# A change to a kernel

A Trainium2 kernel in Tile for eight cores. Each change is traced through the code before it is run; then its result is given, and at the end why.

## The inputs

From the reference program:

~~~python
D_MODEL = 2048
BATCH = 1
SEQ = 256
DEPTH = 1
NSA_HEADS = 8
NSA_GROUPS = 2
NSA_HPG = NSA_HEADS // NSA_GROUPS
NSA_HD = 128
CMP_LEN = 32
CMP_STRIDE = 16
CMP_HID = 256
SLC_LEN = 64
SLC_TOPK = 16
WINDOW = 512
Q_BLOCK = 128
ML_HEADS = 4
ML_DQK = 128
ML_DV = 256
ML_CHUNK = 64
ML_CONV = 4
D_FF = 5632
FFN_CONV = 3
ALPHA = (2 * DEPTH) ** 0.25
BETA = (8 * DEPTH) ** -0.25
LN_EPS = 1e-5
NEG_INF = -1e30
IN_SIZES = (NSA_HEADS * NSA_HD, 3 * 2 * NSA_GROUPS * NSA_HD, 3 * NSA_HEADS,
            2 * ML_HEADS * ML_DQK, ML_HEADS * ML_DV, 2 * ML_HEADS, ML_HEADS * ML_DV, 2 * D_MODEL)
IN_COLS = (NSA_HEADS * NSA_HD + 3 * 2 * NSA_GROUPS * NSA_HD + 3 * NSA_HEADS
           + 2 * ML_HEADS * ML_DQK + ML_HEADS * ML_DV + 2 * ML_HEADS + ML_HEADS * ML_DV + 2 * D_MODEL)
kernel_name = "nsa_mlstm_convffn_hybrid"
_drawn_inputs = setup_float32
def setup_float32(seed: int = 0) -> dict:
    key = jax.random.key(0)
    ks = jax.random.split(key, 24)
    def nrm(k, shape, scale):
        return jax.random.normal(k, shape, jnp.float32) * scale
    d = D_MODEL
    ml_qk_w = 2 * ML_HEADS * ML_DQK
    f_bias = jnp.linspace(3.0, 6.0, ML_HEADS)[None, :] + nrm(ks[9], (DEPTH, ML_HEADS), 0.1)
    i_bias = nrm(ks[10], (DEPTH, ML_HEADS), 0.1)
    return {
        "x": nrm(ks[0], (BATCH, SEQ, d), 1.0),
        "c": nrm(ks[1], (BATCH, d), 1.0),
        "w_ada": nrm(ks[2], (DEPTH, d, 6 * d), d ** -0.5),
        "b_ada": nrm(ks[3], (DEPTH, 6 * d), 0.01),
        "w_in": nrm(ks[4], (DEPTH, d, IN_COLS), d ** -0.5),
        "cmp_pe": nrm(ks[5], (DEPTH, 2, CMP_LEN, NSA_HD), 0.02),
        "cmp_w1": nrm(ks[6], (DEPTH, 2, CMP_LEN * NSA_HD, CMP_HID), (CMP_LEN * NSA_HD) ** -0.5),
        "cmp_w2": nrm(ks[7], (DEPTH, 2, CMP_HID, NSA_HD), CMP_HID ** -0.5),
        "ml_conv_w": nrm(ks[8], (DEPTH, ML_CONV, ml_qk_w), ML_CONV ** -0.5),
        "ml_conv_b": nrm(ks[11], (DEPTH, ml_qk_w), 0.01),
        "ml_gate_b": jnp.concatenate([i_bias, f_bias], axis=-1),
        "ml_norm_g": 1.0 + nrm(ks[12], (DEPTH, ML_HEADS * ML_DV), 0.02),
        "w_br_nsa": nrm(ks[13], (DEPTH, NSA_HEADS * NSA_HD, d), (NSA_HEADS * NSA_HD) ** -0.5),
        "w_br_ml": nrm(ks[14], (DEPTH, ML_HEADS * ML_DV, d), (ML_HEADS * ML_DV) ** -0.5),
        "w_o": nrm(ks[15], (DEPTH, d, d), BETA * d ** -0.5),
        "w_up": nrm(ks[16], (DEPTH, d, 2 * D_FF), d ** -0.5),
        "ffn_conv_w": nrm(ks[17], (DEPTH, FFN_CONV, D_FF), FFN_CONV ** -0.5),
        "ffn_conv_b": nrm(ks[18], (DEPTH, D_FF), 0.01),
        "w_down": nrm(ks[19], (DEPTH, D_FF, d), BETA * D_FF ** -0.5),
        "ln_g": 1.0 + nrm(ks[20], (DEPTH, 2, d), 0.02),
        "ln_b": nrm(ks[21], (DEPTH, 2, d), 0.01),
    }
def setup_float32(seed=0):
    import zlib
    import numpy as np
    out = dict(_drawn_inputs(seed))
    spreads = {}
    factors = {'b_ada': 6.782,
     'cmp_pe': 198.59,
     'ml_conv_b': 23.334,
     'ml_norm_g': 92.963,
     'ffn_conv_b': 22.893,
     'ln_b': 3.865}
    for name, (base, spread) in spreads.items():
        noise = np.random.default_rng([zlib.crc32(name.encode()), seed]).standard_normal(out[name].shape)
        drawn = base * np.exp(spread * noise) if base else spread * noise
        out[name] = __import__('jax').numpy.asarray(drawn.astype(out[name].dtype))
    for name, factor in factors.items():
        out[name] = (out[name] * factor).astype(out[name].dtype)
    return out
def setup_inputs():
    return {k: jnp.asarray(v).astype(jnp.bfloat16) for k, v in setup_float32(0).items()}
~~~

## The kernel

This version passes the check below.

~~~python
import numpy as np
from concourse import mybir, bass
F32 = mybir.dt.float32
BF = mybir.dt.bfloat16
ACT = mybir.ActivationFunctionType
OP = mybir.AluOpType
AX = mybir.AxisListType
EIGHT = ("core_a", "core_b", "hbm")
ALPHA = float(2 ** 0.25)
SCALE = float(128 ** -0.5)
EPS = 1e-5
NEG = -1e30
GROUPS = [list(range(8))]
def input_shard_spec():
    return {
        "cmp_w1": (None, "core_a", ("core_b", "hbm"), None),
        "cmp_pe": (None, "core_a", ("core_b", "hbm"), None),
        "ml_conv_w": (None, None, ("core_b", "hbm")),
        "ml_conv_b": (None, ("core_b", "hbm")),
        "w_br_nsa": (None, None, EIGHT),
        "w_br_ml": (None, None, EIGHT),
        "w_o": (None, EIGHT, None),
        "ffn_conv_w": (None, None, EIGHT),
        "ffn_conv_b": (None, EIGHT),
        "w_down": (None, EIGHT, None),
    }
def _core_table():
    out = np.zeros((8, 128, 804), np.float32)
    part = np.arange(128)
    tok_in = part % 32
    keys = np.arange(256)
    blocks = np.arange(15)
    for r in range(8):
        tok = 32 * r + tok_in
        out[r, :, 0:256] = np.where(keys[None] <= tok[:, None], 0.0, NEG)
        valid = (16 * blocks + 31)[None] <= tok[:, None]
        out[r, :, 256:271] = np.where(valid, 0.0, NEG)
        out[r, :, 272:287] = valid
        out[r, :, 288:544] = keys[None] == tok[:, None]
        for half in range(2):
            src = half * 128 + part
            out[r, :, 544 + 128 * half:672 + 128 * half] = src[:, None] == tok[None]
        flag = 1.0 if r >= 4 else 0.0
        out[r, :, 800] = flag
        out[r, :, 801] = 1.0 - flag
        out[r, :, 802] = 1.0 - 2.0 * flag
    return out.reshape(8 * 128, 804)
def _static_f32():
    out = np.zeros((128, 388), np.float32)
    p = np.arange(128)
    out[:, 0:128] = (p[:, None] % 16 == p[None] % 16) / 8.0
    out[:, 128:256] = np.eye(128)
    out[:, 256:260] = p[:, None] // 32 == np.arange(4)[None]
    out[0:4, 260:388] = np.arange(4)[:, None] == p[None] // 32
    return out
def _static_bf16():
    out = np.zeros((128, 1392), np.float32)
    p = np.arange(128)
    out[:, 0:128] = np.eye(128)
    wide = np.zeros((128, 240), np.float32)
    wide[p, 112 + p % 16] = 0.5
    out[:, 128:368] = wide
    row = np.arange(64)
    for m in range(8):
        out[0:64, 368 + 128 * m:496 + 128 * m] = row[:, None] == 8 * (p[None] // 16) + m
    return out
def kernel(tc, ins, outs):
    import contextlib
    import ml_dtypes
    nc = tc.nc
    out = outs[0]
    tbl_core = nc.inline_tensor(_core_table().astype(ml_dtypes.bfloat16), name="tblcore")
    tbl_f32 = nc.inline_tensor(_static_f32(), name="tblfull")
    tbl_bf = nc.inline_tensor(_static_bf16().astype(ml_dtypes.bfloat16), name="tblhalf")
    with contextlib.ExitStack() as stack:
        P = stack.enter_context(tc.sbuf_pool(name="main", bufs=1))
        BIG = stack.enter_context(tc.sbuf_pool(name="big", bufs=1))
        PS = stack.enter_context(tc.psum_pool(name="ps", bufs=8))
        def sb(shape, dt, name, **kw):
            return P.tile(shape, dt, name=name, **kw)
        def ps(shape, name, dt=F32):
            return PS.tile(shape, dt, name=name, tag="bank")
        pid = nc.sync.partition_id()
        spid = nc.scalar.partition_id()
        gpid = nc.gpsimd.partition_id()
        vpid = nc.vector.partition_id()
        mod1_all = sb([128, 8, 4], F32, "mod1_all")
        a_all = sb([128, 8, 2, 256], BF, "a_all")
        b_all = sb([128, 8, 2, 256], BF, "b_all")
        c_all = sb([128, 8, 2, 32], BF, "c_all")
        h_all = sb([128, 8, 60], F32, "h_all")
        yn_all = sb([128, 8, 8, 32], BF, "yn_all")
        ym_all = sb([128, 8, 8, 32], BF, "ym_all")
        mod2_all = sb([64, 128], BF, "mod2_all")
        a_flat = a_all[:].rearrange("p r g t -> p (r g t)")
        b_flat = b_all[:].rearrange("p r g t -> p (r g t)")
        r1_all = [a_flat[:, 2048 * t:2048 * t + 2048] for t in range(2)]
        r2_all = r1_all
        h2_all = b_flat.rearrange("p (t r k q) -> p t r k q", t=2, r=8, k=16)
        fin_all = [b_flat[:, 2048 * t:2048 * t + 2048].rearrange("p (r f) -> p r f", r=8) for t in range(2)]
        shared = [mod1_all, a_all, b_all, c_all, h_all, yn_all, ym_all, mod2_all]
        cc = stack.enter_context(tc.collective(
            replica_groups=GROUPS, shared_outs=[t[:] for t in shared], sems=24))
        sems = iter(cc.sems)
        def share(dst, src, **pattern):
            sem = next(sems)
            inc = cc.remote_dma_broadcast_einops(dst, src, remote_sem=sem, **pattern)
            trig = cc.last_trigger
            cc.wait_inc(sem, inc, acquire=[dst])
            return trig
        def dep(a, b):
            tc.add_manual_dep(a.ins, b.ins.name, mybir.DependencyInfo(mybir.DependencyClass.Sync, mybir.DependencyReason.DATA),
                              reason="hold bulk loads behind an exchange")
        bulk = []
        def ld(dst, src, after=None, **kw):
            ins_ = nc.sync.dma_start(out=dst, in_=src, **kw)
            if after is not None:
                dep(ins_, after)
            elif len(bulk) >= 3:
                dep(ins_, bulk[-3])
            bulk.append(ins_)
        mhalf = sb([128, 1], F32, "mhalf")
        nc.gpsimd.memset(mhalf[:], -0.5)
        cw = ins["ffn_conv_w"][0]
        cb = ins["ffn_conv_b"][0]
        c_sb = sb([16, 128], BF, "c_sb")
        nc.scalar.dma_start(out=c_sb[:], in_=ins["c"][0].rearrange("(k p) -> k p", p=128))
        ca = sb([20, 128], BF, "ca")
        for j in range(2):
            nc.scalar.dma_start(out=ca[16 + 2 * j:18 + 2 * j, :],
                                in_=ins["b_ada"][0].rearrange("(s c) -> s c", s=6)[j, bass.ds(spid * 256, 256)].rearrange("(h p) -> h p", p=128))
        cst = sb([128, 1392], BF, "cst")
        nc.scalar.dma_start(out=cst[:, 0:368], in_=tbl_bf[:, 0:368])
        flag_bf = sb([128, 4], BF, "flag_bf")
        nc.scalar.dma_start(out=flag_bf[:], in_=tbl_core[bass.ds(spid * 128, 128), 800:804])
        ident = cst[:, 0:128]
        pick = cst[:, 128:368]
        rows = sb([26, 128], BF, "rows")
        rowl = sb([32, 128], BF, "rowl")
        nc.gpsimd.memset(rowl[:], 0.0)
        cw = ins["ffn_conv_w"][0]
        cb = ins["ffn_conv_b"][0]
        nc.scalar.dma_start(out=rows[0:8, :], in_=ins["ml_conv_w"][0].rearrange("j (b p) -> (j b) p", p=128))
        nc.scalar.dma_start(out=rows[8:10, :], in_=ins["ml_conv_b"][0].rearrange("(b p) -> b p", p=128))
        nc.gpsimd.dma_start(out=rows[10:18, :], in_=ins["cmp_pe"][0, 0])
        nc.gpsimd.dma_start(out=rows[18:26, :], in_=ins["ml_norm_g"][0].rearrange("(k p) -> k p", p=128))
        xh = [P.tile([128, 2048], BF, name=f"xh{t}", tag=f"xh{t}") for t in range(2)]
        x_sb = [P.tile([128, 2048], BF, name=f"x_sb{t}", tag=f"part{t}") for t in range(2)]
        xr = ins["x"][0].rearrange("(t p) d -> p t d", p=128)
        for t in range(2):
            ld(x_sb[t][:], xr[:, t, :])
        ada = ins["w_ada"][0].rearrange("(k p) (s c) -> p k s c", p=128, s=6)
        ada1 = [BIG.tile([128, 16, 256], BF, name=f"ada1_{s}", offset=s * 8192) for s in range(2)]
        for s in range(2):
            for h in range(2):
                ld(ada1[s][:, 8 * h:8 * h + 8, :], ada[:, 8 * h:8 * h + 8, s, bass.ds(pid * 256, 256)])
        w_in = ins["w_in"][0].rearrange("(k p) c -> p k c", p=128)
        def unit(off, name, offset, after=None):
            w = BIG.tile([128, 16, 256], BF, name=name, offset=offset)
            for h in range(2):
                ld(w[:, 8 * h:8 * h + 8, :], w_in[:, 8 * h:8 * h + 8, bass.ds(off, 256)], after if h == 0 else None)
            return w
        ge = lambda n: (pid + (8 - n)) // 8
        wA = unit(pid * 256 + 1024 + ge(3) * 256 + ge(4) * 280, "wA", 16384)
        gb = sb([4, 2], BF, "gb")
        nc.gpsimd.dma_start(out=gb[:], in_=ins["ml_gate_b"][0].rearrange("(s h) -> h s", s=2), allow_slow_non_contiguous=True)
        ct = sb([16, 128], F32, "ct")
        nc.scalar.activation(ct[:], c_sb[:], ACT.Tanh, scale=0.5)
        ch = sb([16, 128], F32, "ch")
        nc.vector.tensor_scalar(ch[:], c_sb[:], 0.5, None, OP.mult)
        nc.vector.scalar_tensor_tensor(ca[0:16, :], ct[:], 1.0, ch[:], OP.add, OP.mult)
        pc_ = ps([128, 20], "pc_", BF)
        nc.tensor.transpose(pc_[:], ca[:], ident[0:20, 0:20])
        cT = sb([128, 16], BF, "cT")
        nc.vector.tensor_copy(cT[:], pc_[:, 0:16])
        bada1 = sb([128, 2, 2], F32, "bada1")
        nc.vector.tensor_copy(bada1[:].rearrange("p s h -> p (s h)"), pc_[:, 16:20])
        for t in range(2):
            st = sb([128, 4, 6], F32, f"xst{t}")
            for j in range(4):
                nc.vector.bn_stats(st[:, j, :], x_sb[t][:, 512 * j:512 * j + 512])
            mv = sb([128, 2], F32, f"xmv{t}")
            nc.vector.bn_aggr(mv[:], st[:].rearrange("p a b -> p (a b)"))
            rs = sb([128, 1], F32, f"xrs{t}")
            nc.vector.tensor_scalar(rs[:], mv[:, 1:2], EPS, None, OP.add)
            nc.gpsimd.tensor_tensor(rs[:], rs[:], mhalf[:], OP.pow)
            nc.vector.tensor_scalar(xh[t][:], x_sb[t][:], mv[:, 0:1], rs[:], OP.subtract, OP.mult)
        pcol = ps([128, 26], "pcol", BF)
        nc.tensor.transpose(pcol[:], rows[:], ident[0:26, 0:26])
        cols = sb([128, 26], F32, "cols")
        nc.vector.tensor_copy(cols[:], pcol[:])
        taps = cols[:, 0:8].rearrange("p (j b) -> p b j", b=2)
        tapb = cols[:, 8:10]
        peT = cols[:, 10:18]
        ng = cols[:, 18:26]
        flags = sb([128, 4], F32, "flags")
        nc.vector.tensor_copy(flags[:], flag_bf[:])
        tapf = sb([128, 2, 4], F32, "tapf")
        nc.vector.tensor_scalar(tapf[:], taps, flags[:, 0:1], None, OP.mult)
        nc.vector.tensor_scalar(tapf[:, :, 3:4], tapf[:, :, 3:4], flags[:, 1:2], None, OP.add)
        tapbh = sb([128, 2], F32, "tapbh")
        nc.vector.tensor_scalar(tapbh[:], tapb, flags[:, 0:1], 0.5, OP.mult, OP.mult)
        diag = sb([128, 2, 4, 128], BF, "diag")
        for b in range(2):
            for j in range(4):
                nc.gpsimd.tensor_scalar(diag[:, b, j, :], ident, tapf[:, b, j:j + 1], None, OP.mult)
        xT = []
        for g in range(4):
            pt = ps([128, 4, 256], f"xT{g}", BF)
            xT.append(pt)
        pm = ps([128, 4], "pm")
        for t in range(2):
            for g in range(4):
                for i in range(4):
                    k = 4 * g + i
                    nc.tensor.transpose(xT[g][:, i, 128 * t:128 * t + 128], xh[t][:, 128 * k:128 * k + 128], ident)
            for h in range(2):
                for k in range(16):
                    nc.tensor.matmul(pm[:, 2 * t + h:2 * t + h + 1], ada1[t][:, k, 128 * h:128 * h + 128], cT[:, k:k + 1],
                                     start=(k == 0), stop=(k == 15))
        mod1 = sb([128, 4], F32, "mod1")
        nc.vector.tensor_tensor(mod1[:, 0:2], pm[:, 0:2], bada1[:, 0, :], OP.add)
        t_mod1 = nc.vector.scalar_tensor_tensor(mod1[:, 2:4], pm[:, 2:4], 1.0, bada1[:, 1, :], OP.add, OP.add)
        share(mod1_all[:], mod1[:], repeat="R p f -> S p R f")
        core = sb([128, 804], BF, "core")
        stat = sb([128, 388], F32, "stat")
        wB = unit(pid * 256 + 1792 + ge(1) * 256 + ge(3) * 792, "wB", 24576, t_mod1)
        wC = unit(pid * 256 + ge(4) * 3616, "wC", 32768)
        ld(core[:], tbl_core[bass.ds(pid * 128, 128), :])
        ld(stat[:], tbl_f32[:])
        ld(cst[:, 368:1392], tbl_bf[:, 368:1392])
        cw1 = P.tile([128, 8, 256], BF, name="cw1", tag="cw1")
        ld(cw1[:], ins["cmp_w1"][0, 0].rearrange("(p h) c -> h p c", h=128))
        cw2 = sb([128, 2, 2, 128], BF, "cw2")
        ld(cw2[:], ins["cmp_w2"][0].rearrange("v (h p) d -> p v h d", p=128))
        hT = P.tile([128, 16, 256], BF, name="hT", tag="hT")
        order = [0, 4, 5, 1, 6, 2, 7, 3, 12, 8, 13, 9, 14, 10, 15, 11]
        for k in order:
            sc = mod1_all[:, k // 2, 2 + k % 2:3 + k % 2]
            sh = mod1_all[:, k // 2, k % 2:k % 2 + 1]
            if (k // 4) % 2 == 0:
                nc.scalar.activation(hT[:, k, :], xT[k // 4][:, k % 4, :], ACT.Identity, bias=sh, scale=sc)
            else:
                nc.vector.tensor_scalar(hT[:, k, :], xT[k // 4][:, k % 4, :], sc, sh, OP.mult, OP.add)
        def project_t(dst, w):
            for b in range(2):
                for n, k in enumerate(order):
                    nc.tensor.matmul(dst[:, b, :], w[:, k, 128 * b:128 * b + 128], hT[:, k, :], start=(n == 0), stop=(n == 15))
        ub = sb([128, 2, 259], BF, "ub")
        nc.gpsimd.memset(ub[:, :, 0:3], 0.0)
        for b in range(2):
            psA = ps([128, 256], "psA")
            for n, k in enumerate(order):
                nc.tensor.matmul(psA[:], wA[:, k, 128 * b:128 * b + 128], hT[:, k, :], start=(n == 0), stop=(n == 15))
            nc.scalar.copy(ub[:, b, 3:259], psA[:])
        psB = ps([128, 2, 256], "psB")
        def project_b(t):
            for k in range(16):
                nc.tensor.matmul(psB[:, t, :], hT[:, k, 128 * t:128 * t + 128], wB[:, k, :], start=(k == 0), stop=(k == 15))
        project_b(0)
        at = P.tile([128, 2, 256], F32, name="at", tag="sm0")
        ah = P.tile([128, 2, 256], F32, name="ah", tag="sm1")
        a_snd = P.tile([128, 2, 256], BF, name="a_snd", tag="mg")
        for b in range(2):
            psF = ps([128, 256], "psF")
            for j in range(4):
                nc.tensor.matmul(psF[:], diag[:, b, j, :], ub[:, b, j:j + 256], start=(j == 0), stop=(j == 3))
            nc.scalar.activation(at[:, b, :], psF[:], ACT.Tanh, bias=tapbh[:, b:b + 1], scale=0.5)
            nc.vector.tensor_scalar(ah[:, b, :], psF[:], 0.5, tapbh[:, b:b + 1], OP.mult, OP.add)
            nc.vector.tensor_scalar(at[:, b, :], at[:, b, :], flags[:, 2:3], 1.0, OP.max, OP.add)
            t_a = nc.vector.tensor_tensor(a_snd[:, b, :], at[:, b, :], ah[:, b, :], OP.mult)
        share(a_all[:], a_snd[:], repeat="R p b t -> S p R b t")
        wD = [unit(pid * 256 + 5664 + 2048 * i, f"wD{i}", 40960 + 8192 * i, t_a if i == 0 else None) for i in range(2)]
        project_b(1)
        b_snd = P.tile([128, 2, 256], BF, name="b_snd", tag="h2")
        for t in range(2):
            nc.vector.tensor_copy(b_snd[:, t, :], psB[:, t, :])
        share(b_all[:], b_snd[:], repeat="R p t c -> S p R t c")
        psC = ps([128, 2, 256], "psC")
        project_t(psC, wC)
        c_snd = sb([128, 8, 2, 32], BF, "c_snd")
        nc.scalar.copy(c_snd[:].rearrange("p s b t -> p b s t"), psC[:].rearrange("p b (s t) -> p b s t", s=8))
        share(c_all[:].rearrange("p r b t -> p r (b t)"), c_snd[:].rearrange("p s b t -> p s (b t)"), rearrange="R p S f -> S p R f")
        wbn = BIG.tile([128, 8, 256], BF, name="wbn", offset=0)
        ld(wbn[:], ins["w_br_nsa"][0].rearrange("(k p) c -> p k c", p=128))
        wbm = BIG.tile([128, 8, 256], BF, name="wbm", offset=4096)
        ld(wbm[:], ins["w_br_ml"][0].rearrange("(k p) c -> p k c", p=128))
        wo = BIG.tile([128, 2, 2048], BF, name="wo", offset=8192)
        for h in range(2):
            ld(wo[:, h, :], ins["w_o"][0].rearrange("(k p) c -> p k c", p=128)[:, h, :])
        ada2 = []
        for s in range(4):
            w = BIG.tile([128, 16, 256], BF, name=f"ada2_{s}", offset=(61440, 69632, 16384, 24576)[s])
            for h in range(2):
                ld(w[:, 8 * h:8 * h + 8, :], ada[:, 8 * h:8 * h + 8, 2 + s, bass.ds(pid * 256, 256)])
            ada2.append(w)
        xo = sb([128, 2, 256], BF, "xo")
        for t in range(2):
            ld(xo[:, t, :], ins["x"][0, bass.ds(pid * 16 + 128 * t, 16), :].rearrange("p (c f) -> c p f", c=8))
        lnv = sb([128, 4, 256], BF, "lnv")
        for i in range(2):
            for j, nm in enumerate(("ln_g", "ln_b")):
                ld(lnv[:, 2 * j + i, :], ins[nm][0, i].rearrange("(c f) -> c f", c=8).unsqueeze(1).to_broadcast([8, 16, 256]))
        small = []
        for j in range(4):
            small.append(nc.gpsimd.dma_start(out=rowl[24 + 2 * j:26 + 2 * j, :],
                                in_=ins["b_ada"][0].rearrange("(s c) -> s c", s=6)[2 + j, bass.ds(gpid * 256, 256)].rearrange("(h p) -> h p", p=128)))
        for j in range(3):
            small.append(nc.gpsimd.dma_start(out=rowl[6 * j:6 * j + 5, :], in_=cw[j, 0:640].rearrange("(k p) -> k p", p=128)))
            small.append(nc.gpsimd.dma_start(out=rowl[6 * j + 5:6 * j + 6, 0:64], in_=cw[j, 640:704].unsqueeze(0)))
        small.append(nc.gpsimd.dma_start(out=rowl[18:23, :], in_=cb[0:640].rearrange("(k p) -> k p", p=128)))
        small.append(nc.gpsimd.dma_start(out=rowl[23:24, 0:64], in_=cb[640:704].unsqueeze(0)))
        for ins_ in small:
            dep(ins_, t_a)
        blk = sb([128, 8, 2, 15], BF, "blk")
        a5 = a_all[:].rearrange("p r g (n s q) -> p r g n s q", s=2, q=8)
        kv = vpid // 4
        jh = (vpid % 4) // 2
        jl = vpid % 2
        src5 = a5[:, bass.ds(kv, 1), :, bass.ds(jh, 15), bass.ds(jl, 1), :]
        for g in range(2):
            nc.vector.tensor_tensor(blk[:, :, g, :].rearrange("p q n -> p n q"),
                                    src5[:, :, g, :, :, :].rearrange("p o n s q -> p (o n s) q"),
                                    peT.unsqueeze(1).to_broadcast([128, 15, 8]), OP.add)
        psH = ps([128, 2, 30], "psH")
        for hh in range(2):
            for q in range(8):
                nc.tensor.matmul(psH[:, hh, :], cw1[:, q, 128 * hh:128 * hh + 128], blk[:, q, :, :].rearrange("p g n -> p (g n)"),
                                 start=(q == 0), stop=(q == 7))
        h_snd = sb([128, 60], F32, "h_snd")
        nc.vector.tensor_copy(h_snd[:], psH[:].rearrange("p a b -> p (a b)"))
        share(h_all[:], h_snd[:], repeat="R p f -> S p R f")
        gif = sb([128, 2, 8], F32, "gif")
        nc.vector.tensor_copy(gif[:], b_all[:, 7, :, 0:8])
        identf = stat[:, 128:256]
        psI = ps([4, 2, 256], "psI")
        for s in range(2):
            for t in range(2):
                nc.tensor.transpose(psI[:, s, 128 * t:128 * t + 128], gif[:, t, 4 * s:4 * s + 4], identf)
        psGs = ps([128, 24], "psGs")
        for t in range(2):
            nc.tensor.matmul(psGs[:], core[:, 544 + 128 * t:672 + 128 * t], b_all[:, 2, t, 0:24], start=(t == 0), stop=(t == 1))
        tg = sb([128, 2, 4, 3], F32, "tg")
        nc.scalar.activation(tg[:].rearrange("p g h b -> p (g h b)"), psGs[:], ACT.Tanh, scale=0.5)
        tgm = sb([128, 6, 4], F32, "tgm")
        for g in range(2):
            nc.vector.tensor_tensor(tgm[:, 3 * g:3 * g + 3, :], tg[:, g, :, :].rearrange("p h b -> p b h"),
                                    stat[:, 256:260].unsqueeze(1).to_broadcast([128, 3, 4]), OP.mult)
        gat = sb([128, 6], F32, "gat")
        nc.vector.tensor_reduce(gat[:], tgm[:], AX.X, OP.add)
        gt = [sb([128, 2, 256], BF, f"gt{i}") for i in range(2)]
        def merge_gate(i, b):
            pD = ps([128, 256], f"psD{i}{b}")
            for n, k in enumerate(order):
                nc.tensor.matmul(pD[:], wD[i][:, k, 128 * b:128 * b + 128], hT[:, k, :], start=(n == 0), stop=(n == 15))
            nc.scalar.activation(gt[i][:, b, :], pD[:], ACT.Tanh, scale=0.5)
        mask = core[:, 0:256]
        qo = sb([128, 2, 2, 32], BF, "qo")
        nc.vector.tensor_copy(qo[:], a_all[:, 4:6, :, bass.ds(vpid * 32, 32)])
        psM = ps([128, 256], "psM")
        for m in range(4):
            nc.tensor.matmul(psM[32 * m:32 * m + 32, :], qo[:, m // 2, m % 2, :], a_all[:, 6 + m // 2, m % 2, :], start=True, stop=True)
        gbf = sb([4, 2], F32, "gbf")
        nc.vector.tensor_copy(gbf[:], gb[:])
        fr = sb([4, 256], F32, "fr")
        nc.vector.tensor_scalar(fr[:], psI[:, 1, :], gbf[:, 1:2], None, OP.add)
        fa = sb([4, 256], F32, "fa")
        nc.vector.scalar_tensor_tensor(fa[:], fr[:], -1.0, fr[:], OP.mult, OP.max)
        fe = sb([4, 256], F32, "fe")
        nc.scalar.activation(fe[:], fa[:], ACT.Exp, scale=-1.0)
        fl = sb([4, 256], F32, "fl")
        nc.scalar.activation(fl[:], fe[:], ACT.Ln, bias=1.0)
        merge_gate(0, 0)
        h1 = sb([128, 2, 60], F32, "h1")
        nc.vector.tensor_reduce(h1[:], h_all[:].rearrange("p (v j) f -> p v f j", v=2), AX.X, OP.add)
        hx = sb([128, 2, 60], F32, "hx")
        nc.vector.tensor_tensor(hx[:], h1[:], h1[:], OP.mult)
        nc.vector.tensor_scalar(hx[:], hx[:], 0.044715, 1.0, OP.mult, OP.add)
        nc.vector.tensor_tensor(hx[:], hx[:], h1[:], OP.mult)
        nc.scalar.activation(hx[:], hx[:], ACT.Tanh, scale=float(np.sqrt(2.0 / np.pi)))
        nc.vector.tensor_scalar(h1[:], h1[:], 0.5, None, OP.mult)
        gel = sb([128, 2, 2, 2, 15], BF, "gel")
        nc.vector.scalar_tensor_tensor(gel[:].rearrange("p v h g n -> p v (h g n)"), hx[:], 1.0, h1[:], OP.add, OP.mult)
        psK = ps([128, 30], "psK")
        for hh in range(2):
            nc.tensor.matmul(psK[:], cw2[:, 0, hh, :], gel[:, 0, hh].rearrange("p g n -> p (g n)"), start=(hh == 0), stop=(hh == 1))
        kcT = sb([128, 2, 15], BF, "kcT")
        nc.vector.tensor_copy(kcT[:].rearrange("p g n -> p (g n)"), psK[:])
        psV = ps([15, 2, 128], "psV")
        for g in range(2):
            for hh in range(2):
                nc.tensor.matmul(psV[:, g, :], gel[:, 1, hh, g, :], cw2[:, 1, hh, :], start=(hh == 0), stop=(hh == 1))
        vc = sb([15, 2, 128], BF, "vc")
        nc.vector.tensor_copy(vc[:], psV[:])
        lf = sb([4, 256], F32, "lf")
        nc.vector.scalar_tensor_tensor(lf[:], fr[:], 0.0, fl[:], OP.min, OP.subtract)
        one4 = sb([4, 256], F32, "one4")
        nc.gpsimd.memset(one4[:], 1.0)
        rb = sb([4, 2, 256], F32, "rb")
        nc.vector.tensor_tensor_scan(rb[:, 1, :], one4[:], lf[:], 0.0, OP.mult, OP.add)
        nc.vector.scalar_tensor_tensor(rb[:, 0, :], psI[:, 0, :], gbf[:, 0:1], rb[:, 1, :], OP.add, OP.subtract)
        ynT = sb([128, 8, 32], BF, "ynT")
        soft = []
        for g in range(2):
            qg = c_all[:, 2 * g:2 * g + 2, :, :].rearrange("p r b t -> p (r b t)")
            psS = ps([128, 2, 256], f"psS{g}")
            for br in range(2):
                nc.tensor.matmul(psS[:, br, :], qg, a_all[:, 2 + br, g, :], start=True, stop=True)
            psSc = ps([128, 15], f"psSc{g}")
            nc.tensor.matmul(psSc[:], qg, kcT[:, g, :], start=True, stop=True)
            soft.append((psS, psSc))
        def softmax(g):
            psS, psSc = soft[g]
            sm = P.tile([128, 2, 256], F32, name=f"sm{g}", tag=f"sm{g}")
            smc = sb([128, 15], F32, f"smc{g}")
            mx = sb([128, 3], F32, f"mx{g}")
            for br in range(2):
                nc.vector.tensor_tensor_reduce(sm[:, br, :], psS[:, br, :], mask, 1.0, -3.0e38, OP.add, OP.max, mx[:, 1 + br:2 + br])
            nc.vector.tensor_tensor_reduce(smc[:], psSc[:], core[:, 256:271], 1.0, -1.0e29, OP.add, OP.max, mx[:, 0:1])
            nc.vector.tensor_scalar(mx[:], mx[:], -SCALE, None, OP.mult)
            den = sb([128, 3], F32, f"den{g}")
            pe_ = P.tile([128, 2, 256], F32, name=f"pexp{g}", tag=f"pexp{g}")
            pec = sb([128, 15], F32, f"pexpc{g}")
            for br in range(2):
                nc.scalar.activation(pe_[:, br, :], sm[:, br, :], ACT.Exp, bias=mx[:, 1 + br:2 + br], scale=SCALE, accum_out=den[:, 1 + br:2 + br])
            nc.scalar.activation(pec[:], smc[:], ACT.Exp, bias=mx[:, 0:1], scale=SCALE, accum_out=den[:, 0:1])
            rd = sb([128, 3], F32, f"rd{g}")
            nc.vector.tensor_scalar(den[:], den[:], 1.0e-30, None, OP.max)
            nc.vector.reciprocal(rd[:], den[:])
            co = sb([128, 3], F32, f"co{g}")
            nc.vector.scalar_tensor_tensor(co[:], gat[:, 3 * g:3 * g + 3], 1.0, rd[:], OP.add, OP.mult)
            pb = sb([128, 2, 256], BF, f"pb{g}")
            for br in range(2):
                nc.vector.tensor_scalar(pb[:, br, :], pe_[:, br, :], co[:, 1 + br:2 + br], 0.5, OP.mult, OP.mult)
            pbc = sb([128, 15], BF, f"pbc{g}")
            nc.vector.tensor_scalar(pbc[:], pec[:], co[:, 0:1], 0.5, OP.mult, OP.mult)
            return pb, pbc
        def turn(g, pb, pbc):
            psT = ps([128, 5, 128], f"psT{g}", BF)
            for br in range(2):
                for kt in range(2):
                    nc.tensor.transpose(psT[:, 2 * br + kt, :], pb[:, br, 128 * kt:128 * kt + 128], ident)
            nc.tensor.transpose(psT[0:15, 4, :], pbc[:], ident)
            pT = sb([128, 4, 128], BF, f"pT{g}")
            pTc = sb([15, 128], BF, f"pTc{g}")
            nc.scalar.copy(pT[:], psT[:, 0:4, :])
            nc.scalar.copy(pTc[:], psT[0:15, 4, :])
            return pT, pTc
        def weigh(g, pT, pTc):
            psO = ps([128, 128], f"psO{g}")
            for br in range(2):
                for kt in range(2):
                    nc.tensor.matmul(psO[:], b_all[:, br, kt, 128 * g:128 * g + 128], pT[:, 2 * br + kt, :], start=(br + kt == 0), stop=False)
            nc.tensor.matmul(psO[:], vc[:, g, :], pTc[:], start=False, stop=True)
            nc.vector.tensor_copy(ynT[:, 4 * g:4 * g + 4, :].rearrange("p h t -> p (h t)"), psO[:])
        pr0 = softmax(0)
        merge_gate(0, 1)
        psR = ps([128, 2, 256], "psR")
        nc.tensor.matmul(psR[:].rearrange("p a b -> p (a b)"), stat[0:4, 260:388], rb[:].rearrange("p a b -> p (a b)"), start=True, stop=True)
        rm = sb([128, 256], F32, "rm")
        mu = sb([128, 1], F32, "mu")
        nc.vector.tensor_tensor_reduce(rm[:], psR[:, 0, :], mask, 1.0, 0.0, OP.add, OP.max, mu[:])
        own = P.tile([128, 256], F32, name="own", tag="hm")
        bt = sb([128, 1], F32, "bt")
        nc.vector.tensor_tensor(own[:], psR[:, 1, :], core[:, 288:544], OP.mult)
        nc.vector.tensor_reduce(bt[:], own[:], AX.X, OP.add)
        nmu = sb([128, 1], F32, "nmu")
        nc.vector.tensor_scalar(nmu[:], mu[:], -1.0, None, OP.mult)
        nmt = sb([128, 1], F32, "nmt")
        nc.vector.tensor_tensor(nmt[:], nmu[:], bt[:], OP.subtract)
        wgt = sb([128, 256], F32, "wgt")
        nc.scalar.activation(wgt[:], rm[:], ACT.Exp, bias=nmu[:])
        flo = sb([128, 1], F32, "flo")
        nc.scalar.activation(flo[:], nmt[:], ACT.Exp)
        smt = sb([128, 256], BF, "smt")
        dn = sb([128, 1], F32, "dn")
        nc.vector.scalar_tensor_tensor(smt[:], psM[:], SCALE, wgt[:], OP.mult, OP.mult, accum_out=dn[:])
        merge_gate(1, 0)
        pr1 = softmax(1)
        t0 = turn(0, *pr0)
        psMT = ps([128, 2, 128], "psMT", BF)
        for kt in range(2):
            nc.tensor.transpose(psMT[:, kt, :], smt[:, 128 * kt:128 * kt + 128], ident)
        mT = sb([128, 2, 128], BF, "mT")
        nc.scalar.copy(mT[:], psMT[:])
        t1 = turn(1, *pr1)
        merge_gate(1, 1)
        psN = ps([128, 256], "psN")
        for m in range(4):
            for kt in range(2):
                nc.tensor.matmul(psN[32 * m:32 * m + 32, :], mT[:, kt, 32 * m:32 * m + 32], b_all[:, 3 + m, kt, :],
                                 start=(kt == 0), stop=(kt == 1))
        weigh(0, *t0)
        weigh(1, *t1)
        share(yn_all[:], ynT[:], repeat="R p k t -> S p R k t")
        nc.vector.scalar_tensor_tensor(dn[:], dn[:], -1.0, dn[:], OP.mult, OP.max)
        nc.vector.tensor_tensor(dn[:], dn[:], flo[:], OP.max)
        rdn = sb([128, 1], F32, "rdn")
        nc.vector.reciprocal(rdn[:], dn[:])
        hm = P.tile([128, 256], F32, name="hm", tag="hm")
        nc.vector.tensor_scalar(hm[:], psN[:], rdn[:], None, OP.mult)
        mst = sb([128, 6], F32, "mst")
        nc.vector.bn_stats(mst[:], hm[:])
        mmv = sb([128, 2], F32, "mmv")
        nc.vector.bn_aggr(mmv[:], mst[:])
        mrs = sb([128, 1], F32, "mrs")
        nc.vector.tensor_scalar(mrs[:], mmv[:, 1:2], EPS, None, OP.add)
        nc.gpsimd.tensor_tensor(mrs[:], mrs[:], mhalf[:], OP.pow)
        hn = sb([128, 256], BF, "hn")
        nc.vector.tensor_scalar(hn[:], hm[:], mmv[:, 0:1], mrs[:], OP.subtract, OP.mult)
        psY = ps([128, 2, 128], "psY", BF)
        for hf in range(2):
            nc.tensor.transpose(psY[:, hf, :], hn[:, 128 * hf:128 * hf + 128], ident)
        ngh = sb([128, 8], F32, "ngh")
        nc.vector.tensor_scalar(ngh[:], ng, 0.5, None, OP.mult)
        og = sb([128, 8, 32], F32, "og")
        nc.scalar.activation(og[:], c_all[:, 4:8, :, :].rearrange("p r b t -> p (r b) t"), ACT.Tanh, scale=0.5)
        nc.vector.scalar_tensor_tensor(og[:], og[:], 1.0, ngh[:].unsqueeze(2).to_broadcast([128, 8, 32]), OP.add, OP.mult)
        ymT = sb([128, 8, 32], BF, "ymT")
        for hf in range(2):
            nc.vector.tensor_tensor(ymT[:].rearrange("p (m h) t -> p m h t", h=2)[:, :, hf, :],
                                    psY[:, hf, :].rearrange("p (m t) -> p m t", m=4),
                                    og[:].rearrange("p (m h) t -> p m h t", h=2)[:, :, hf, :], OP.mult)
        share(ym_all[:], ymT[:], repeat="R p k t -> S p R k t")
        w_up = ins["w_up"][0].rearrange("(k p) (s c) -> p k s c", p=128, s=2)
        wup = [None] * 4
        def load_up(q):
            w = BIG.tile([128, 4, 2, 704], BF, name=f"wup{q}", offset=16384 + 11264 * q)
            for s in range(2):
                ld(w[:, :, s, :], w_up[:, 4 * q:4 * q + 4, s, bass.ds(pid * 704, 704)])
            wup[q] = w
        load_up(3)
        load_up(2)
        pcol2 = ps([128, 32], "pcol2", BF)
        nc.tensor.transpose(pcol2[:], rowl[:], ident[0:32, 0:32])
        coll = sb([128, 32], F32, "coll")
        nc.vector.tensor_copy(coll[:], pcol2[:])
        pm2 = ps([128, 8], "pm2")
        for s in (0, 1, 2, 3):
            for h in range(2):
                for k in range(16):
                    nc.tensor.matmul(pm2[:, 2 * s + h:2 * s + h + 1], ada2[s][:, k, 128 * h:128 * h + 128], cT[:, k:k + 1],
                                     start=(k == 0), stop=(k == 15))
        m2 = sb([128, 8], BF, "m2")
        nc.vector.tensor_tensor(m2[:, 0:4], pm2[:, 0:4], coll[:, 24:28], OP.add)
        nc.vector.scalar_tensor_tensor(m2[:, 4:6], pm2[:, 4:6], 1.0, coll[:, 28:30], OP.add, OP.add)
        nc.vector.tensor_tensor(m2[:, 6:8], pm2[:, 6:8], coll[:, 30:32], OP.add)
        pm2t = ps([8, 128], "pm2t", BF)
        nc.tensor.transpose(pm2t[:], m2[:], ident)
        m2t = sb([8, 128], BF, "m2t")
        nc.vector.tensor_copy(m2t[:], pm2t[:])
        share(mod2_all[:], m2t[:], repeat="R m f -> S (R m) f")
        load_up(1)
        load_up(0)
        wdn = []
        for k in range(6):
            w = BIG.tile([128, 2048], BF, name=f"wdn{k}", offset=61440 + 4096 * k)
            n = 128 if k < 5 else 64
            ld(w[0:n, :], ins["w_down"][0, 128 * k:128 * k + n, :])
            wdn.append(w)
        mg = P.tile([128, 2, 256], BF, name="mg", tag="mg")
        mtmp = []
        for i, (yall, w) in enumerate(((yn_all, wbn), (ym_all, wbm))):
            mm = P.tile([128, 2, 256], F32, name=f"mm{i}", tag=f"pexp{i}")
            for dh in range(2):
                pb_ = ps([128, 256], f"psBr{i}{dh}")
                for kt in range(8):
                    nc.tensor.matmul(pb_[:], w[:, kt, 128 * dh:128 * dh + 128], yall[:, :, kt, :], start=(kt == 0), stop=(kt == 7))
                nc.vector.scalar_tensor_tensor(mm[:, dh, :], gt[i][:, dh, :], 1.0, pb_[:], OP.add, OP.mult)
                if i == 1:
                    nc.vector.tensor_tensor(mg[:, dh, :], mtmp[0][:, dh, :], mm[:, dh, :], OP.add)
            mtmp.append(mm)
        def evacuate(dst, src, i):
            if i % 2 == 0:
                nc.scalar.copy(dst, src)
            else:
                nc.vector.tensor_copy(dst, src)
        def send_half(part, recv, t, h):
            share(recv[t][:, 1024 * h:1024 * h + 1024], part[t][:, 1024 * h:1024 * h + 1024], rearrange="R (S p) f -> S (R p) f")
        def gather(recv, t):
            z = ps([128, 256], "psZ")
            for c in range(8):
                nc.tensor.matmul(z[:], pick[:, 112 - 16 * c:240 - 16 * c], recv[t][:, 256 * c:256 * c + 256], start=(c == 0), stop=(c == 7))
            return z
        def norm(z, gain, dst, name):
            st6 = sb([128, 6], F32, name + "s")
            nc.vector.bn_stats(st6[:], z)
            yield
            mv = sb([128, 2], F32, name + "m")
            nc.vector.bn_aggr(mv[:], st6[:])
            nc.vector.scalar_tensor_tensor(mv[:, 1:2], mv[:, 0:1], mv[:, 0:1], mv[:, 1:2], OP.mult, OP.add)
            pq = ps([128, 2], "psq")
            nc.tensor.matmul(pq[:], stat[:, 0:128], mv[:], start=True, stop=True)
            yield
            mr = sb([128, 2], F32, name + "r")
            nv = sb([128, 1], F32, name + "v")
            nc.vector.tensor_copy(mr[:, 0:1], pq[:, 0:1])
            nc.vector.scalar_tensor_tensor(nv[:], mr[:, 0:1], mr[:, 0:1], pq[:, 1:2], OP.mult, OP.subtract)
            nc.vector.tensor_scalar(nv[:], nv[:], -1.0, EPS, OP.mult, OP.add)
            nc.gpsimd.tensor_tensor(mr[:, 1:2], nv[:], mhalf[:], OP.pow)
            nc.vector.scalar_tensor_tensor(dst, z, mr[:, 0:1], gain, OP.subtract, OP.mult)
            yield
            return mr[:, 1:2]
        def interleave(chains, lead):
            for _ in range(lead):
                next(chains[0], None)
            live = list(chains)
            while live:
                for g in list(live):
                    try:
                        next(g)
                    except StopIteration:
                        live.remove(g)
        part = [P.tile([128, 2048], BF, name=f"part{t}", tag=f"part{t}") for t in range(2)]
        for t in range(2):
            for n in range(4):
                po = ps([128, 512], "psWo")
                for dh in range(2):
                    nc.tensor.matmul(po[:], mg[:, dh, 128 * t:128 * t + 128], wo[:, dh, 512 * n:512 * n + 512], start=(dh == 0), stop=(dh == 1))
                evacuate(part[t][:, 512 * n:512 * n + 512], po[:], n)
                if n % 2 == 1:
                    send_half(part, r1_all, t, n // 2)
        vec = P.tile([128, 4, 256], F32, name="vec", tag="hT")
        for i in range(2):
            pv = ps([128, 4, 128], f"pv{i}")
            for j in range(4):
                m = 4 * i + j
                nc.tensor.matmul(pv[:, j, :], cst[0:64, 368 + 128 * m:496 + 128 * m], mod2_all[:], start=True, stop=True)
            nc.scalar.copy(vec[:, 2 * i:2 * i + 2, :].rearrange("p a b -> p (a b)"), pv[:].rearrange("p a b -> p (a b)"))
        V_G1, V_SH2, V_SC2, V_G2 = [vec[:, i, :] for i in range(4)]
        V_LG0, V_LG1, V_LB0, V_LB1 = [lnv[:, i, :] for i in range(4)]
        x1 = sb([128, 2, 256], F32, "x1")
        h2 = P.tile([128, 2, 256], BF, name="h2", tag="h2")
        h2s = sb([128, 2, 8, 2, 16], BF, "h2s")
        def chain1(t):
            z = gather(r1_all, t)
            zt = P.tile([128, 256], F32, name=f"zt{t}", tag=f"zt{t}")
            nc.vector.tensor_tensor(zt[:], z[:], V_G1, OP.mult)
            yield
            nc.vector.scalar_tensor_tensor(zt[:], xo[:, t, :], ALPHA, zt[:], OP.mult, OP.add)
            yield
            zg = P.tile([128, 256], F32, name=f"zg{t}", tag=f"sm{t}")
            r = yield from norm(zt[:], V_LG0, zg[:], f"n1{t}")
            nc.vector.scalar_tensor_tensor(x1[:, t, :], zg[:], r, V_LB0, OP.mult, OP.add)
            yield
            r = yield from norm(x1[:, t, :], V_SC2, zg[:], f"n2{t}")
            nc.vector.scalar_tensor_tensor(h2[:, t, :], zg[:], r, V_SH2, OP.mult, OP.add)
            yield
            psH2 = ps([128, 2, 128], f"psH2{t}", BF)
            for dh in range(2):
                nc.tensor.transpose(psH2[:, dh, :], h2[:, t, 128 * dh:128 * dh + 128], ident)
            for dh in range(2):
                evacuate(h2s[:, t, :, dh, :], psH2[:, dh, :].rearrange("q (c p) -> q c p", c=8), dh)
            share(h2_all[:, t].rearrange("p r k q -> p r (k q)"), h2s[:, t].rearrange("p c h q -> p (c h q)"), repeat="R p f -> S p R f")
        interleave([chain1(0), chain1(1)], 4)
        act = sb([128, 6, 256], BF, "act")
        def ffn_tile(j, pa, pg):
            n = pa.shape[0]
            up = P.tile([128, 258], BF, name=f"up{j}", tag="up", bufs=2)
            nc.gpsimd.memset(up[0:n, 0:2], 0.0)
            nc.scalar.copy(up[0:n, 2:258], pa)
            cv = P.tile([128, 256], F32, name=f"cv{j}", tag="cv", bufs=2)
            nc.vector.tensor_scalar(cv[0:n], up[0:n, 0:256], coll[0:n, 0 + j:1 + j], coll[0:n, 18 + j:19 + j], OP.mult, OP.add)
            nc.vector.scalar_tensor_tensor(cv[0:n], up[0:n, 1:257], coll[0:n, 6 + j:7 + j], cv[0:n], OP.mult, OP.add)
            nc.vector.scalar_tensor_tensor(cv[0:n], up[0:n, 2:258], coll[0:n, 12 + j:13 + j], cv[0:n], OP.mult, OP.add)
            th = P.tile([128, 256], F32, name=f"th{j}", tag="th", bufs=2)
            nc.scalar.activation(th[0:n], cv[0:n], ACT.Tanh, scale=0.5)
            nc.vector.scalar_tensor_tensor(cv[0:n], th[0:n], 1.0, cv[0:n], OP.add, OP.mult)
            nc.vector.tensor_tensor(act[0:n, j, :], cv[0:n], pg, OP.mult)
        pu = ps([128, 256], "psU5")
        for t in range(2):
            for s in range(2):
                for k in range(16):
                    nc.tensor.matmul(pu[64 * s:64 * s + 64, 128 * t:128 * t + 128], wup[k // 4][:, k % 4, s, 640:704],
                                     h2_all[:, t, :, k, :], start=(k == 0), stop=(k == 15))
        g5 = sb([64, 256], F32, "g5")
        nc.vector.tensor_copy(g5[:], pu[64:128, :])
        ffn_tile(5, pu[0:64, :], g5[:])
        for j in range(5):
            pu = ps([128, 2, 256], "psU")
            for s in range(2):
                for k in range(16):
                    nc.tensor.matmul(pu[:, s, :], wup[k // 4][:, k % 4, s, 128 * j:128 * j + 128], h2_all[:, :, :, k, :], start=(k == 0), stop=(k == 15))
            ffn_tile(j, pu[:, 0, :], pu[:, 1, :])
        part2 = [P.tile([128, 2048], BF, name=f"partd{t}", tag=f"part{t}") for t in range(2)]
        def down(p, t, j, q):
            n = 64 if j == 5 else 128
            nc.tensor.matmul(p[:], act[0:n, j, 128 * t:128 * t + 128], wdn[j][0:n, 512 * q:512 * q + 512], start=(j == 5), stop=(j == 4))
        def down_done(p, t, q):
            evacuate(part2[t][:, 512 * q:512 * q + 512], p[:], q)
            if q % 2 == 1:
                send_half(part2, r2_all, t, q // 2)
        pd = [ps([128, 512], "psDn") for _ in range(4)]
        for j in (5, 0, 1, 2, 3):
            for q in range(4):
                down(pd[q], 0, j, q)
        for q in range(4):
            down(pd[q], 0, 4, q)
            down_done(pd[q], 0, q)
        for q in range(4):
            p = ps([128, 512], "psDn")
            for j in (5, 0, 1, 2, 3, 4):
                down(p, 1, j, q)
            down_done(p, 1, q)
        def chain2(t):
            z = gather(r2_all, t)
            zt = P.tile([128, 256], F32, name=f"zf{t}", tag=f"zt{t}")
            nc.vector.tensor_tensor(zt[:], z[:], V_G2, OP.mult)
            yield
            nc.vector.scalar_tensor_tensor(zt[:], x1[:, t, :], ALPHA, zt[:], OP.mult, OP.add)
            yield
            zg = P.tile([128, 256], F32, name=f"zh{t}", tag=f"sm{t}")
            r = yield from norm(zt[:], V_LG1, zg[:], f"n3{t}")
            fs = sb([128, 256], BF, f"fs{t}")
            nc.vector.scalar_tensor_tensor(fs[:], zg[:], r, V_LB1, OP.mult, OP.add)
            share(fin_all[t], fs[:], repeat="R q f -> S q R f")
            for c in range(8):
                eng = (nc.sync, nc.scalar)[c % 2]
                eng.dma_start(out=out[0, 128 * t:128 * t + 128, 256 * c:256 * c + 256].rearrange("(r p) f -> p r f", p=16),
                              in_=fin_all[t][16 * c:16 * c + 16, :, :])
        interleave([chain2(0), chain2(1)], 20)
~~~

## The check

Each version is built for the chip and then run in the instruction-level simulator with its race detector on. The run must end, and the outputs must be finite and agree with the reference within bounds. A version can fail by a data race, a semaphore race, a deadlock, NaN or inf, wrong values, a read of memory that it has not written, or a refusal by the build. The simulator fills memory that was never written with NaN and refuses most reads of bytes that still belong to an earlier tile. Tile gives a tile its slot at its first write; tiles of one tag take their slots in the order in which the code first writes them, while other ready work may be reordered; a deadlock over slots is found when the kernel is built.

## Change 1, to the kernel above

~~~diff
--- before.py
+++ after.py
@@ -126,9 +126,8 @@
         c_sb = sb([16, 128], BF, "c_sb")
         nc.scalar.dma_start(out=c_sb[:], in_=ins["c"][0].rearrange("(k p) -> k p", p=128))
         ca = sb([20, 128], BF, "ca")
-        for j in range(2):
-            nc.scalar.dma_start(out=ca[16 + 2 * j:18 + 2 * j, :],
-                                in_=ins["b_ada"][0].rearrange("(s c) -> s c", s=6)[j, bass.ds(spid * 256, 256)].rearrange("(h p) -> h p", p=128))
+        nc.scalar.dma_start(out=ca[16:20, :],
+                            in_=ins["b_ada"][0].rearrange("(s c) -> s c", s=6)[0:2, bass.ds(spid * 256, 256)].rearrange("s (h p) -> h s p", p=128))
         cst = sb([128, 1392], BF, "cst")
         nc.scalar.dma_start(out=cst[:, 0:368], in_=tbl_bf[:, 0:368])
         flag_bf = sb([128, 4], BF, "flag_bf")
@@ -174,7 +173,7 @@
         cT = sb([128, 16], BF, "cT")
         nc.vector.tensor_copy(cT[:], pc_[:, 0:16])
         bada1 = sb([128, 2, 2], F32, "bada1")
-        nc.vector.tensor_copy(bada1[:].rearrange("p s h -> p (s h)"), pc_[:, 16:20])
+        nc.vector.tensor_copy(bada1[:], pc_[:, 16:20].rearrange("p (h s) -> p s h", h=2))
         for t in range(2):
             st = sb([128, 4, 6], F32, f"xst{t}")
             for j in range(4):
@@ -270,6 +269,12 @@
             nc.vector.tensor_scalar(at[:, b, :], at[:, b, :], flags[:, 2:3], 1.0, OP.max, OP.add)
             t_a = nc.vector.tensor_tensor(a_snd[:, b, :], at[:, b, :], ah[:, b, :], OP.mult)
         share(a_all[:], a_snd[:], repeat="R p b t -> S p R b t")
+        nc.sync.dma_start(out=rowl[24:32, :],
+                          in_=ins["b_ada"][0].rearrange("(s c) -> s c", s=6)[2:6, bass.ds(pid * 256, 256)].rearrange("s (h p) -> h s p", p=128))
+        nc.sync.dma_start(out=rowl[0:15, :], in_=cw[:, 0:640].rearrange("j (k p) -> k j p", p=128))
+        nc.sync.dma_start(out=rowl[15:18, 0:64], in_=cw[:, 640:704])
+        nc.sync.dma_start(out=rowl[18:23, :], in_=cb[0:640].rearrange("(k p) -> k p", p=128))
+        nc.sync.dma_start(out=rowl[23:24, 0:64], in_=cb[640:704].unsqueeze(0))
         wD = [unit(pid * 256 + 5664 + 2048 * i, f"wD{i}", 40960 + 8192 * i, t_a if i == 0 else None) for i in range(2)]
         project_b(1)
         b_snd = P.tile([128, 2, 256], BF, name="b_snd", tag="h2")
@@ -301,17 +306,6 @@
         for i in range(2):
             for j, nm in enumerate(("ln_g", "ln_b")):
                 ld(lnv[:, 2 * j + i, :], ins[nm][0, i].rearrange("(c f) -> c f", c=8).unsqueeze(1).to_broadcast([8, 16, 256]))
-        small = []
-        for j in range(4):
-            small.append(nc.gpsimd.dma_start(out=rowl[24 + 2 * j:26 + 2 * j, :],
-                                in_=ins["b_ada"][0].rearrange("(s c) -> s c", s=6)[2 + j, bass.ds(gpid * 256, 256)].rearrange("(h p) -> h p", p=128)))
-        for j in range(3):
-            small.append(nc.gpsimd.dma_start(out=rowl[6 * j:6 * j + 5, :], in_=cw[j, 0:640].rearrange("(k p) -> k p", p=128)))
-            small.append(nc.gpsimd.dma_start(out=rowl[6 * j + 5:6 * j + 6, 0:64], in_=cw[j, 640:704].unsqueeze(0)))
-        small.append(nc.gpsimd.dma_start(out=rowl[18:23, :], in_=cb[0:640].rearrange("(k p) -> k p", p=128)))
-        small.append(nc.gpsimd.dma_start(out=rowl[23:24, 0:64], in_=cb[640:704].unsqueeze(0)))
-        for ins_ in small:
-            dep(ins_, t_a)
         blk = sb([128, 8, 2, 15], BF, "blk")
         a5 = a_all[:].rearrange("p r g (n s q) -> p r g n s q", s=2, q=8)
         kv = vpid // 4
@@ -534,7 +528,8 @@
         pcol2 = ps([128, 32], "pcol2", BF)
         nc.tensor.transpose(pcol2[:], rowl[:], ident[0:32, 0:32])
         coll = sb([128, 32], F32, "coll")
-        nc.vector.tensor_copy(coll[:], pcol2[:])
+        nc.vector.tensor_copy(coll[:, 0:24], pcol2[:, 0:24])
+        nc.vector.tensor_copy(coll[:, 24:32].rearrange("p (s h) -> p s h", h=2), pcol2[:, 24:32].rearrange("p (h s) -> p s h", h=2))
         pm2 = ps([128, 8], "pm2")
         for s in (0, 1, 2, 3):
             for h in range(2):
@@ -656,13 +651,14 @@
         act = sb([128, 6, 256], BF, "act")
         def ffn_tile(j, pa, pg):
             n = pa.shape[0]
+            tap = [coll[0:n, i:i + 1] for i in (range(3 * j, 3 * j + 3))]
             up = P.tile([128, 258], BF, name=f"up{j}", tag="up", bufs=2)
             nc.gpsimd.memset(up[0:n, 0:2], 0.0)
             nc.scalar.copy(up[0:n, 2:258], pa)
             cv = P.tile([128, 256], F32, name=f"cv{j}", tag="cv", bufs=2)
-            nc.vector.tensor_scalar(cv[0:n], up[0:n, 0:256], coll[0:n, 0 + j:1 + j], coll[0:n, 18 + j:19 + j], OP.mult, OP.add)
-            nc.vector.scalar_tensor_tensor(cv[0:n], up[0:n, 1:257], coll[0:n, 6 + j:7 + j], cv[0:n], OP.mult, OP.add)
-            nc.vector.scalar_tensor_tensor(cv[0:n], up[0:n, 2:258], coll[0:n, 12 + j:13 + j], cv[0:n], OP.mult, OP.add)
+            nc.vector.tensor_scalar(cv[0:n], up[0:n, 0:256], tap[0], coll[0:n, 18 + j:19 + j], OP.mult, OP.add)
+            nc.vector.scalar_tensor_tensor(cv[0:n], up[0:n, 1:257], tap[1], cv[0:n], OP.mult, OP.add)
+            nc.vector.scalar_tensor_tensor(cv[0:n], up[0:n, 2:258], tap[2], cv[0:n], OP.mult, OP.add)
             th = P.tile([128, 256], F32, name=f"th{j}", tag="th", bufs=2)
             nc.scalar.activation(th[0:n], cv[0:n], ACT.Tanh, scale=0.5)
             nc.vector.scalar_tensor_tensor(cv[0:n], th[0:n], 1.0, cv[0:n], OP.add, OP.mult)
~~~

### Trace

1. The hunks in order.
 - `ca`: two scalar-queue DMAs into rows 16:18 and 18:20 become one into `ca[16:20, :]`, with source order `h s p`.
 - `bada1`: the copy from `pc_[:, 16:20]` now permutes `(h s)` to `s h`.
 - `rowl`: five `nc.sync` DMAs are added after the `a_all` share, into rows 24:32, 0:15, 15:18 (64 columns), 18:23 and 23:24 (64 columns).
 - `small`: twelve gpsimd DMAs into `rowl` and their `dep(ins_, t_a)` edges go away.
 - `coll`: one 32-column copy becomes a 24-column copy plus a permuted 8-column copy.
 - `ffn_tile`: tap columns change from `j`, `6 + j`, `12 + j` to `3j`, `3j+1`, `3j+2`.
 No pool tag, PSUM bank or shared semaphore is added.

2. The `ca` load. `b_ada` is not in `input_shard_spec`, so `[0]` is 12288 long and views as [6, 2048]. `[0:2, bass.ds(spid * 256, 256)]` is [2, 256], and the last start, spid 7, is 1792, ending at 2048: in bounds. The rearrange gives [h=2, s=2, p=128] with strides 128, 2048, 1. Stream order is (h0,s0), (h0,s1), (h1,s0), (h1,s1), so row 16 + 2h + s holds s-vector half h. Total 512 elements against `ca[16:20, :]`, 4 × 128 = 512.
 Can a [4, 128] destination take a [2, 2, 128] source? The kernel's `ld(xo[:, t, :], ...rearrange("p (c f) -> c p f", c=8))` pairs [128, 256] with [8, 16, 256], and that builds and gives right values. The Trainium skill's DMA page warns against SBUF patterns that step partitions in a later dim. Here the SBUF side stays a plain row slice with partitions in dim 0, and the split dims are on the DRAM side. By that page's rule for the engine count, slowest dims 4 and 2 give k = 2: engine 0 takes rows 16–17 and h0, engine 1 rows 18–19 and h1. The shares match.

3. The `bada1` copy. The transpose `pc_[:] <- ca[:]` puts row r in column r, so column 16 + 2h + s holds (s, h). `pc_[:, 16:20].rearrange("p (h s) -> p s h", h=2)` read at (s, h) gives column 16 + 2h + s. The output `bada1[:]` is [128, 2, 2] indexed (s, h), the same shape.
 Trips: (0,0) reads 16, (0,1) reads 18, (1,0) reads 17, (1,1) reads 19. The users `bada1[:, 0, :]` (shift) and `bada1[:, 1, :]` (scale) therefore get the old values. The operand is a bf16 PSUM read, strided, and the write is fp32 SBUF; the PSUM page allows VectorE to read any dtype at a multiple of its element size. Closed by the index match.
 Rows 0:16 of `ca` are still written by `scalar_tensor_tensor(ca[0:16, :], ...)`; every row has a writer before the transpose.

4. The late `b_ada` rows. The source `[2:6, bass.ds(pid * 256, 256)]` becomes [h=2, s=4, 128]; 1024 elements fill `rowl[24:32, :]` with row 24 + 4h + s, where s counts from section 2. The register is right: `pid` is `nc.sync.partition_id()` and the DMA is on `nc.sync`, where the old one used `gpid` on gpsimd. Slowest dims 8 and 2 give k = 2, four rows per h.
 In `coll`, the input `pcol2[:, 24:32]` as `(h s)` with h=2 gives s=4, and (s, h) reads column 24 + 4h + s. The output `coll[:, 24:32]` as `(s h)` writes column 24 + 2s + h. First, (0,0): 24 to 24. Middle, (2,1): 30 read, 29 written. Last, (3,1): 31 to 31. The users are `coll[:, 24:28]` for s = 0,1, `28:30` for s = 2 (the scale, with + 1.0) and `30:32` for s = 3. All agree with `pm2` column 2s + h.

5. The conv taps. `cw` is `ffn_conv_w[0]`, sharded over eight on the last axis: [3, 704]. `cw[:, 0:640]` rearranged `j (k p) -> k j p` is [5, 3, 128]; 1920 elements equal 15 × 128. Row 3k + j. Engine count: slowest dims 15 and 5, common divisor 5, three rows per k on each side.
 `cw[:, 640:704]` is [3, 64] into `rowl[15:18, 0:64]`, row 15 + j, which is 3·5 + j, so k = 5 continues the formula. After the transpose, `coll` column 3k + j holds tap j of tile k.
 In `ffn_tile(j)`, `range(3 * j, 3 * j + 3)`: j = 5 gives 15, 16, 17; j = 0 gives 0, 1, 2; j = 4 gives 12, 13, 14. `tap[0]` multiplies `up[0:n, 0:256]` (oldest), `tap[1]` `1:257`, `tap[2]` `2:258`, the same roles as old columns `0 + j`, `6 + j`, `12 + j`. The bias stays `18 + j`, and rows 18:23 and 23 are loaded as before. Do the columns 0:24 need permuting in the copy? No: `coll[:, 0:24]` is read only through `ffn_tile`, which carries the new layout.

6. Unwritten bytes. The transpose reads all of `rowl` [32, 128]. Rows 15:18 and 23 receive only 64 columns; columns 64:128 come from `nc.gpsimd.memset(rowl[:], 0.0)`, which stays. Rows covered: 0–14, 15–17, 18–22, 23, 24–31, all 32. For j = 5, `n` is 64, so taps use `coll[0:64]` only; the padded zeros are not applied to data.

7. Ordering. Could a sync DMA land before the gpsimd memset and be zeroed, or race with it? The writers are now on another queue, but both touch the tile `rowl`, and Tile derives the write-after-write edge and the semaphore from the access history. The five destinations are mutually disjoint, so their unordered completion among themselves, which the DMA page warns of, harms nothing. The transpose reads `rowl` and waits for all five writers, including the partial counts, as full completions.

8. The removed `dep(ins_, t_a)`. Did anything rely on it? Its reason text is "hold bulk loads behind an exchange", and the loads read inputs and write `rowl`, which no other instruction uses before the `pcol2` transpose. So the edges carried pacing, not data. No wait elsewhere names `small`; the `sems` iterator is used only by `share`, whose calls are unchanged.

9. Deadlock on the sync queue. The new DMAs are not appended to `bulk`, so `bulk[-3]` still names the same earlier loads. For data they wait only for the early memset, which waits on nothing later. `wD0`, next on the queue, waits for `t_a`, which depends on `wA`, `hT` and the `mod1` exchange, none of which need `rowl`. No cycle forms.
 `gpid` is left with no reader; an unused partition-id value touches no memory.

10. Legality of the second `coll` copy: [128, 4, 2] on both sides, one PSUM input, partitions from dim 0, bf16 to fp32 into SBUF. The two copies write disjoint columns of `coll`, and `m2` waits for its columns. The list comprehension builds three [n, 1] slices, legal fp32 pointer scalars. SBUF space is unchanged, since no tile is added.

11. Weighing. No fault is left. The riskiest new access is the multi-dim DRAM source into a flat row slice (`rowl[0:15, :]` from [5, 3, 128]). It closes on the equal element count, the matched order 3k + j against `range(3 * j, 3 * j + 3)`, and the same kind of pairing in `xo`. What remains is the chance that the builder treats a 15-row by 5×3 pairing otherwise. The forecast is that the version passes with unchanged values.

Verdict before the run: it passes the check (chance of passing: 91 in 100).

### Result

The version passed the check.

## Why change 1 passed

A near version read memory that it had not written, or went out of bounds:

~~~text
concourse.bass_interp.WorkerFailure: Worker process crashed during simulation: 1 (exit code 1), 2 (exit code 1), 3 (exit code 1), 4 (exit code 1), 5 (exit code 1), 6 (exit code 1), 7 (exit code 1)
Worker 1 raised ValueError: ca_126: access pattern [[256, 2], [1, 256]] at element offset 2048, with 2-byte elements, spans bytes [0, 512) of each partition, counted from the tensor's first byte there, but the tensor's bytes there are [0, 256). On trn2 a run past the end does not wrap into the next partition: it lands on whatever is allocated after the tensor in the same one. Keep the access inside the tensor, or allocate one tensor that covers the whole range
[cut]
~~~

From that version to this one:

~~~diff
--- before.py
+++ after.py
@@ -127,6 +127,6 @@
         nc.scalar.dma_start(out=c_sb[:], in_=ins["c"][0].rearrange("(k p) -> k p", p=128))
         ca = sb([20, 128], BF, "ca")
-        nc.scalar.dma_start(out=ca[16:20, :].rearrange("(s h) p -> s h p", h=2),
-                            in_=ins["b_ada"][0].rearrange("(s c) -> s c", s=6)[0:2, bass.ds(spid * 256, 256)].rearrange("s (h p) -> s h p", p=128))
+        nc.scalar.dma_start(out=ca[16:20, :],
+                            in_=ins["b_ada"][0].rearrange("(s c) -> s c", s=6)[0:2, bass.ds(spid * 256, 256)].rearrange("s (h p) -> h s p", p=128))
         cst = sb([128, 1392], BF, "cst")
         nc.scalar.dma_start(out=cst[:, 0:368], in_=tbl_bf[:, 0:368])
@@ -174,5 +174,5 @@
         nc.vector.tensor_copy(cT[:], pc_[:, 0:16])
         bada1 = sb([128, 2, 2], F32, "bada1")
-        nc.vector.tensor_copy(bada1[:].rearrange("p s h -> p (s h)"), pc_[:, 16:20])
+        nc.vector.tensor_copy(bada1[:], pc_[:, 16:20].rearrange("p (h s) -> p s h", h=2))
         for t in range(2):
             st = sb([128, 4, 6], F32, f"xst{t}")
@@ -270,7 +270,7 @@
             t_a = nc.vector.tensor_tensor(a_snd[:, b, :], at[:, b, :], ah[:, b, :], OP.mult)
         share(a_all[:], a_snd[:], repeat="R p b t -> S p R b t")
-        nc.sync.dma_start(out=rowl[24:32, :].rearrange("(s h) p -> s h p", h=2),
-                          in_=ins["b_ada"][0].rearrange("(s c) -> s c", s=6)[2:6, bass.ds(pid * 256, 256)].rearrange("s (h p) -> s h p", p=128))
-        nc.sync.dma_start(out=rowl[0:15, :].rearrange("(j k) p -> j k p", j=3), in_=cw[:, 0:640].rearrange("j (k p) -> j k p", p=128))
+        nc.sync.dma_start(out=rowl[24:32, :],
+                          in_=ins["b_ada"][0].rearrange("(s c) -> s c", s=6)[2:6, bass.ds(pid * 256, 256)].rearrange("s (h p) -> h s p", p=128))
+        nc.sync.dma_start(out=rowl[0:15, :], in_=cw[:, 0:640].rearrange("j (k p) -> k j p", p=128))
         nc.sync.dma_start(out=rowl[15:18, 0:64], in_=cw[:, 640:704])
         nc.sync.dma_start(out=rowl[18:23, :], in_=cb[0:640].rearrange("(k p) -> k p", p=128))
@@ -529,5 +529,6 @@
         nc.tensor.transpose(pcol2[:], rowl[:], ident[0:32, 0:32])
         coll = sb([128, 32], F32, "coll")
-        nc.vector.tensor_copy(coll[:], pcol2[:])
+        nc.vector.tensor_copy(coll[:, 0:24], pcol2[:, 0:24])
+        nc.vector.tensor_copy(coll[:, 24:32].rearrange("p (s h) -> p s h", h=2), pcol2[:, 24:32].rearrange("p (h s) -> p s h", h=2))
         pm2 = ps([128, 8], "pm2")
         for s in (0, 1, 2, 3):
@@ -651,5 +652,5 @@
         def ffn_tile(j, pa, pg):
             n = pa.shape[0]
-            tap = [coll[0:n, i:i + 1] for i in ((15, 16, 17) if j == 5 else (j, 5 + j, 10 + j))]
+            tap = [coll[0:n, i:i + 1] for i in (range(3 * j, 3 * j + 3))]
             up = P.tile([128, 258], BF, name=f"up{j}", tag="up", bufs=2)
             nc.gpsimd.memset(up[0:n, 0:2], 0.0)
~~~

The easiest place to break was the SBUF side of the merged DMAs. The near version split the row axis of the destination: `ca[16:20, :].rearrange("(s h) p -> s h p", h=2)`. Its outer step is two rows, 2 × 128 = 256 elements, with the inner dimensions merged into a run of 256. The message shows exactly that pattern, `[[256, 2], [1, 256]]` at element offset 2048 (row 16 × 128). A run of 256 two-byte elements is 512 bytes in a partition where `ca` has 256. The DMA page gives the rule that a DMA takes the partitions of its SBUF side from dim 0 alone, with later steps applied inside that partition's row; the message adds that a run past the row's end does not wrap into the next partition.

This version writes `out=ca[16:20, :]`, a plain row slice, and puts the split on the DRAM side as `"s (h p) -> h s p"`. Rows then arrive as 16 + 2h + s, and `pc_[:, 16:20].rearrange("p (h s) -> p s h", h=2)` restores the order along the free axis, where such steps are legal. `rowl[24:32, :]` and `rowl[0:15, :]` are treated alike, undone by the second `coll` copy and by `range(3 * j, 3 * j + 3)`. The near run stopped at `ca`; its `rowl` splits showed no result.

On a chip. No chip run of this version is shown, and a pass in the simulator leaves that open.

The trace in hindsight. The forecast was right. Step 2 decided it: "the SBUF side stays a plain row slice with partitions in dim 0". Steps 3 to 5 recount correctly: columns 16, 18, 17, 19; 24 + 4h + s to 24 + 2s + h; taps 3j to 3j + 2.

Step 7 has the right conclusion in unclear words: the transpose waits for all five writers, "including the partial counts, as full completions". The DMA page says only the full 16 means all data landed; the plain statement is that each writer's full count is awaited. Step 8's "which no other instruction uses before the `pcol2` transpose" is false as written: the memset that steps 6 and 7 name writes `rowl` first. Its conclusion stands, because step 7 orders the loads behind that memset.

The pass settles step 11's doubt about pairing 15 rows with [5, 3, 128] in the build and simulator. The engine counts k = 2 and k = 5 in steps 2, 4 and 5 rest on the page's rule and are not run.

To carry over. When several small row loads are merged into one DMA, check that the SBUF side keeps a plain row slice with partitions in dim 0 only, put the reordering on the DRAM side, and recount every reader's index against the new row order.
